# A change to a kernel

A Trainium2 kernel in raw Bass. Each change is traced through the code before it is run; then its result is given, and at the end why.

## The inputs

From the reference program:

~~~python
D_MODEL = 1024
BATCH = 1
SEQ = 512
DEPTH = 1
CHUNK = 64
Q_BLOCK = 128
MIX_WIDTH = D_MODEL
POOL_WIDTH = MIX_WIDTH // 2
POOL_WINDOWS = (2, 4, 8, 16)
POOL_GROUPS = len(POOL_WINDOWS)
POOL_GROUP_DIM = POOL_WIDTH // POOL_GROUPS
ATTN_WIDTH = MIX_WIDTH - POOL_WIDTH
DIFF_HEAD_DIM = 64
V_HEAD_DIM = 2 * DIFF_HEAD_DIM
N_DIFF_HEADS = ATTN_WIDTH // V_HEAD_DIM
IN_WIDTH = POOL_WIDTH + 3 * ATTN_WIDTH
D_FF = 2816
CONV_WIDTH = 3
ROPE_THETA = 10000.0
EPS = 1e-6
PLE_DIM = 256
ATT_HEADS = 8
ATT_HEAD_DIM = 64
KV_LATENT = 128
IDX_HEADS = 8
IDX_HEAD_DIM = 64
TOPK_MAX = 256
ATT_SCALE = ATT_HEAD_DIM ** -0.5
IDX_W_SCALE = (IDX_HEADS ** -0.5) * (IDX_HEAD_DIM ** -0.5)
REL_BUCKETS = 32
REL_MAX_DIST = 128
HG_HEADS = 4
HG_KEY_DIM = 128
HG_VAL_DIM = 128
ATT_WIDTH = ATT_HEADS * ATT_HEAD_DIM
IDX_Q_WIDTH = IDX_HEADS * IDX_HEAD_DIM
HG_KW = HG_HEADS * HG_KEY_DIM
HG_VW = HG_HEADS * HG_VAL_DIM
N_IN = sum(IN_SPLITS)
_drawn_inputs = setup_inputs
def setup_inputs(seed=0):
    out = dict(first_inputs(seed))
    for name, value in second_inputs(seed + 1).items():
        if name != "x":
            out[name + "_2"] = value
    return out
def setup_inputs(seed=0):
    import zlib
    import numpy as np
    out = dict(_drawn_inputs(seed))
    spreads = {}
    factors = {'lambda_k2': 6.949,
     'conv_b': 2.762,
     'rel_bias_2': 4.572,
     'kv_norm_g_2': 3.614,
     'kidx_norm_g_2': 3.128,
     'b_gate_2': 8.0,
     'ffn2_pre_g_2': 2.889,
     'ffn2_post_g_2': 4.305,
     'ple_pre_g_2': 18.262,
     'hgrn_lb_2': 3.087,
     'hgrn_norm_g_2': 4.877,
     'ple_post_g_2': 3.143}
    for name, (base, spread) in spreads.items():
        noise = np.random.default_rng([zlib.crc32(name.encode()), seed]).standard_normal(out[name].shape)
        drawn = base * np.exp(spread * noise) if base else spread * noise
        out[name] = __import__('jax').numpy.asarray(drawn.astype(out[name].dtype))
    for name, factor in factors.items():
        out[name] = (out[name] * factor).astype(out[name].dtype)
    return out
~~~

## The kernel

This version passes the check below. Parts that the changes do not touch are left out, as marked.

~~~python
from contextlib import ExitStack
import numpy as np
import concourse.bass as bass
from concourse import mybir
F32 = mybir.dt.float32
F32R = mybir.dt.float32r
BF16 = mybir.dt.bfloat16
I32 = mybir.dt.int32
ALU = mybir.AluOpType
ACT = mybir.ActivationFunctionType
AX_X = mybir.AxisListType.X
P = 128
T = 512
# ... lines 14 to 17 left out
QB = T // P
EPS = 1e-6
HEADS = 4
DSA_HEADS = 8
# ... lines 22 to 72 left out
def spread(first_tile, end_tile, rates):
    steps, at, end = [], first_tile * DC, end_tile * DC
# ... lines 75 to 87 left out
DSA_STEPS = DSA_HEADS * QB
# ... lines 89 to 99 left out
def _tiles(name, first, end, over=BANKS, start=0):
# ... lines 101 to 113 left out
_tiles("olat", 0, DSA_HEADS, 2, 2)
# ... lines 115 to 123 left out
AUX = {}
def _aux(*name):
    AUX[name] = len(AUX)
# ... lines 127 to 176 left out
STAT = {n: i for i, n in enumerate(
# ... lines 178 to 202 left out
def constants():
    i = np.arange(P)
    ident = np.eye(P, dtype=np.float32)
# ... lines 206 to 234 left out
def two_blocks(nc, ins, spill, bias_rows, out):
    with ExitStack() as ctx:
# ... lines 237 to 240 left out
        def placer(start, end):
            at = [start]
            def put(name, shape, dtype=F32):
# ... lines 244 to 246 left out
                assert at[0] <= end, (name, at[0] - end)
# ... lines 248 to 264 left out
        ident = keep("ident", [P, P])
# ... lines 266 to 270 left out
        inverse = keep("inverse", [P, 4 * QB])
        diagonal = keep("diagonal", [P, T])
        rstd = keep("rstd", [P, T])
# ... lines 274 to 278 left out
        small = keep("small", [P, 64])
# ... lines 280 to 286 left out
        both_g = small[:, 48:56]
        folded = small[:, 56:60]
# ... lines 289 to 302 left out
        rel = r1("rel", [32, DSA_HEADS])
        bias_slot = r1("bias_slot", [DSA_HEADS, BIAS_COLS])
# ... lines 305 to 322 left out
        ya = placer(ya_at, room_end)("ya", [P, 4, T])
        r2 = placer(room_at, ya_at)
        v2 = r2("v2", [P, QB, HEADS, P])
        r2_split = r2.at[0]
        ckv_raw = r2("ckv_raw", [P, T])
        kidx_raw = r2("kidx_raw", [P, T])
        kidx = r2("kidx", [P, T])
        widx_t = r2("widx_t", [P, T])
        wuk = r2("wuk", [P, 4, P])
        qidx = r2("qidx", [P, 4, T])
        after_scores = r2.at[0]
        t_bias = r2("t_bias", [P, 2, T])
        r2_under = placer(r2.at[0], ya_at)
        qa = r2_under("qa", [P, 2, T])
# ... lines 337 to 344 stand in the diff
        ckv = r2("ckv", [P, T])
        ckv_tok = r2("ckv_tok", [P, QB, P])
        widx = r2("widx", [P, QB, DSA_HEADS])
        wuv = r2("wuv", [P, DSA_HEADS, 64])
        tri = r2("tri", [P, P])
        score = [tri] + [r2(f"score{i}", [P, (i + 1) * P]) for i in range(1, QB)]
        best = r2("best", [P, 8])
        attn2_t = r2("attn2_t", [P, 2, T])
        olat = r2("olat", [P, 2, T])
        r3 = placer(r2_split, after_scores)
# ... lines 355 to 378 left out
        bank = [ctx.enter_context(nc.psum_tensor(f"bank{i}", [P, T], F32)) for i in range(8)]
        stat_bank = bank[7]
        def tile_bank(stage, i):
            return bank[TILE[stage, i][0]]
        def aux_bank(*name):
            return bank[BANKS + AUX[name] % AUX_BANKS]
        def tile_sem(stage, i):
            return bank_free[TILE[stage, i][0]]
        def tile_read(stage, i):
            return tile_sem(stage, i), TILE[stage, i][1] + 1
        def tile_done(stage, i):
            if stage.startswith("down"):
                return unit_done, UNIT[stage][0] + 8 * (i // 4) + 5 + i % 4
            return unit_done, UNIT[stage][0] + i + 1
        def norm_of(name):
            group, h = name[:-1], name[-1]
# ... lines 395 to 400 stand in the diff
            return aux_sem(*name), AUX[name] // AUX_BANKS + 1
        def prm(name, i=0, rows=P):
            return par[0:rows, PARAMS[name][0] + i:PARAMS[name][0] + i + 1]
        def sem(name):
            return ctx.enter_context(nc.semaphore(name))
        raw_loaded = [sem(f"raw_loaded{i}") for i in range(SLOTS)]
        unit_high = sem("unit_high")
        unit_split = sem("unit_split")
        unit_done = sem("unit_done")
        bank_free = [sem(f"bank_free{i}") for i in range(BANKS + AUX_BANKS)]
        aux_ready = sem("aux_ready")
        aux_free = [sem(f"aux_free{i}") for i in range(AUX_BANKS)]
        head_ready = sem("head_ready")
# ... lines 414 to 418 left out
        rstd_ready = sem("rstd_ready")
# ... lines 420 to 444 left out
        bias_out = sem("bias_out")
        high_done = sem("high_done")
        silu_ready = sem("silu_ready")
        product_ready = sem("product_ready")
        gate_ready = sem("gate_ready")
        hidden_ready = sem("hidden_ready")
        norm_ready = sem("norm_ready")
        relu_used = sem("relu_used")
        spill_out = [sem(f"spill_out{i}") for i in range(2)]
# ... lines 454 to 460 stand in the diff
        f_ready = sem("f_ready")
        logf_ready = sem("logf_ready")
        k_ready = sem("k_ready")
        diff_ready = sem("diff_ready")
        decay_ready = sem("decay_ready")
        qk_ready = sem("qk_ready")
        gates_loaded = [sem(f"gates_loaded{i}") for i in range(2)]
        cos_scaled = sem("cos_scaled")
        ple_open = sem("ple_open")
# ... lines 470 to 479 left out
        def _(sp):
# ... lines 481 to 515 left out
            sp.dma_start(ident[:, :], ins["c_ident"]).then_inc(const_loaded, 16)
# ... lines 517 to 524 left out
        def _(pool):
# ... lines 526 to 530 left out
            def split_units(name, start, end):
                first, size = UNIT[name][0], UNIT[name][2] * P
                loops = max(0, end - start) // SLOTS
# ... lines 534 to 538 left out
                for i in range(start, end):
# ... lines 540 to 562 left out
            pool.wait_ge(rstd_ready, STAT["kidx"] + 1)
            for a in range(DSA_STEPS + 4):
                if a < DSA_STEPS:
                    h, i = a // QB, a % QB
                    end, first_col = (i + 1) * P, (QB - 1 - i) * P
# ... lines 568 to 584 left out
        def _(pe):
            mm = nc.tensor.matmul
            def wait(pair):
                pe.wait_ge(pair[0], pair[1])
# ... lines 589 to 634 left out
            def stat_bank_free(name):
                if STAT[name]:
                    pe.wait_ge(rstd_ready, STAT[name])
# ... lines 638 to 743 left out
            def aux1(t):
                name = aux_of_tile1(t)
                dst = aux_wait(*name)
                wait(tile_read("proj1", t))
                if name[0] == "rope":
                    mm(dst[:, :], rot[:, :], unrot[:, name[1] % 2, :], start=True, stop=True).then_inc(aux_ready, 1)
                else:
# ... lines 751 to 753 left out
                    step.then_inc(aux_ready, 1)
# ... lines 755 to 774 left out
            for a in range(ATT_STEPS + 2):
# ... lines 776 to 781 left out
                if a < ATT_STEPS:
                    h, i = a // QB, a % QB
                    end = (i + 1) * P
# ... lines 785 to 790 left out
                    for dst in scores:
                        mm(dst[:, end - 64:end], neg_row[0:1, :], one_row[0:1, :], start=False,
                           stop=True).then_inc(aux_ready, 1)
# ... lines 794 to 799 left out
                if 1 <= a <= ATT_STEPS:
# ... lines 801 to 805 left out
                    step.then_inc(aux_ready, 1)
                if a < 2:
                    dst = aux_wait("bias", a)
                    cols = slice(0, T) if a == 0 else slice(T, BIAS_COLS)
                    mm(dst[0:DSA_HEADS, 0:cols.stop - cols.start], rel[:, :], onehot[:, cols], start=True,
                       stop=True).then_inc(aux_ready, 1)
                if a in POOL_AT:
# ... lines 813 to 815 left out
                    mm(dst[:, :], pool_w[:, g, :], pool_d[:, g % 2, :], start=True, stop=True).then_inc(aux_ready, 1)
                if a >= 2:
# ... lines 818 to 823 left out
                    dst = tile_bank("attn", h)
                    for j in range(i + 1):
                        step = mm(dst[:, i * P:(i + 1) * P], v1[:, j, h, :], attn_t[:, b % 2, j * P:(j + 1) * P],
                                  start=(j == 0), stop=(j == i))
                    if i == QB - 1:
                        step.then_inc(head_ready, 1)
# ... lines 830 to 851 left out
            for i in range(AUX_BANKS):
                wait(tile_read("up2", i))
            for n in range(LEAD2):
# ... lines 855 to 858 left out
                for kind, m in AFTER2[n]:
                    if kind == "stat":
                        pe.wait_ge(head_sq, 5 + (m == "kidx"))
                        stat_bank_free(m)
                        sum_columns(sq[:, int(m == "kidx"), :]).then_inc(total_ready, 1)
                    elif kind == "spread":
                        spread(m)
                    elif kind == "wturn":
                        dst = aux_wait(kind, m)
                        wait(tile_read("proj2", 2))
                        for j in range(QB):
                            step = pe.transpose(dst[:, j * 8:j * 8 + 8], widx_t[0:8, j * P:(j + 1) * P],
                                                ident[0:8, 0:8])
                        step.then_inc(aux_ready, 1)
                    elif kind == "ckvtok":
                        dst = aux_wait(kind, m)
                        pe.wait_ge(norm_ready, 1)
                        for j in range(QB):
                            step = pe.transpose(dst[:, j * P:(j + 1) * P], ckv[:, j * P:(j + 1) * P], ident[:, :])
                        step.then_inc(aux_ready, 1)
                    elif kind == "qlat":
                        dst = aux_wait(kind, m)
                        wait(tile_read("proj2", 7 + m // 2))
                        rows = slice(64 * (m % 2), 64 * (m % 2) + 64)
                        mm(dst[:, :], wuk[rows, m // 2, :], qa[rows, (m // 2) % 2, :], start=True,
                           stop=True).then_inc(aux_ready, 1)
                    elif kind == "vturn":
                        dst = aux_wait(kind, m)
                        wait(tile_read("proj2", 11 + m))
                        for j in range(QB):
                            step = pe.transpose(dst[:, j * P:(j + 1) * P], i_t[:, m % 2, j * P:(j + 1) * P],
                                                ident[:, :])
                        step.then_inc(aux_ready, 1)
                    else:
# ... lines 893 to 895 left out
                        wait(tile_read("proj2", 3 + h // 2))
                        rows = slice(64 * (h % 2), 64 * (h % 2) + 64)
                        mm(dst[:, 0:(i + 1) * P], qidx[rows, h // 2, i * P:(i + 1) * P],
                           kidx[rows, 0:(i + 1) * P], start=True, stop=True).then_inc(aux_ready, 1)
            for a in range(DSA_STEPS + 4):
                if a < DSA_STEPS:
                    h, i = a // QB, a % QB
                    end = (i + 1) * P
                    dst = aux_wait("logit", a)
                    wait(aux_read("qlat", h))
                    mm(dst[:, 0:end], qlat[:, h, i * P:end], ckv[:, 0:end], start=True,
                       stop=True).then_inc(aux_ready, 1)
# ... lines 908 to 916 stand in the diff
                    fill("proj2", FILL2[a])
                if 3 <= a < DSA_STEPS + 3:
                    b = a - 3
                    h, i = b // QB, b % QB
# ... lines 921 to 926 stand in the diff
                        step = mm(dst[:, i * P:(i + 1) * P], ckv_tok[:, j, :],
                                  attn2_t[:, b % 2, j * P:(j + 1) * P], start=(j == 0), stop=(j == i))
                    if i == QB - 1:
                        step.then_inc(head_ready, 1)
                if a >= 11 and a % 8 == 3:
                    t = (a - 11) // 8
                    dst = aux_wait("ya", t)
                    wait(tile_read("olat", 2 * t))
                    wait(tile_read("olat", 2 * t + 1))
                    for n in range(2):
                        step = mm(dst[64 * n:64 * n + 64, :], wuv[:, 2 * t + n, :], olat[:, n, :], start=True,
                                  stop=True)
                    step.then_inc(aux_ready, 1)
            fill("proj2", FILL2[GAP2])
            def hgrn_out(h):
# ... lines 942 to 946 left out
                dst = tile_bank("hgrn", h)
                for i in range(QB):
# ... lines 949 to 953 left out
                    for n, (j, pairs) in enumerate(blocks):
                        step = mm(dst[:, i * P:(i + 1) * P], v2[:, j, h, :], pairs, start=(n == 0),
                                  stop=(n == len(blocks) - 1))
                step.then_inc(head_ready, 1)
            for h in range(HEADS):
# ... lines 959 to 961 left out
                for j in range(QB):
                    cols = slice(j * P, (j + 1) * P)
                    step = mm(dst[:, cols], hk[:, s, cols], hq[:, s, cols], start=True, stop=True)
                step.then_inc(aux_ready, 1)
                for l, b in enumerate(LEVELS):
# ... lines 967 to 975 left out
                    for j, q0, n, col in pieces:
                        step = mm(dst[:, col:col + n], qk[:, e % 2, j * P:(j + 1) * P], qk[:, e % 2, q0:q0 + n],
                                  start=True, stop=True)
                    step.then_inc(aux_ready, 1)
# ... lines 980 to 985 left out
            for i, units in [(0, 1), (2, 0), (1, 1), (3, 2)] + [(i, 1) for i in range(4, 2 * DC)]:
# ... lines 987 to 989 left out
                unit_blocks(first + i, 4, tile_bank("branch", i), chunks, a_hi, a_lo, True, True,
                            ready=(act_ready, SPLIT["y"] + chunks) if i < 2 else None, units=units)
                if i == 0:
                    sum_head("hgrn", HEADS - 1)
                    aux_all_free(len(AUX))
# ... lines 995 to 1000 left out
            hidden("up3", "pre2", len(AUX))
            down("down3", 2)
            for i in range(DC):
                dst, u = tile_bank("pproj", i), UNIT["pproj"][0] + i // 4
# ... lines 1005 to 1012 left out
                for c in range(2):
                    cols = slice((2 * (i % 4) + c) * P, (2 * (i % 4) + c + 1) * P)
                    wh, wl = w_hi[:, u % SLOTS, cols], w_lo[:, u % SLOTS, cols]
                    mm(dst[:, :], wh, p_split[:, c, :], start=(c == 0), stop=False)
                    mm(dst[:, :], wh, p_split[:, 2 + c, :], start=False, stop=False)
                    step = mm(dst[:, :], wl, p_split[:, c, :], start=False, stop=(c == 1))
                step.then_inc(unit_done if i % 4 == 3 else head_ready, 1)
# ... lines 1020 to 1024 left out
        def _(act):
            fn = nc.scalar.activation
            def wait(pair):
                act.wait_ge(pair[0], pair[1])
            def unit_high_part(u, it=0, per_loop=0):
# ... lines 1030 to 1033 left out
                fn(w_hi[:, slot, 0:size], raw[:, slot, 0:size], ACT.Copy).then_inc(unit_high, 1)
# ... lines 1035 to 1058 left out
            def take_root(name, width, columns=QB):
                act.wait_ge(total_ready, SUM[name] + 1)
                fn(root[:, 0:columns], stat_bank[:, 0:columns], ACT.Sqrt, bias=prm("eps"), scale=1.0 / width).then_inc(
# ... lines 1062 to 1068 left out
            def high(c, dst):
                act.wait_ge(chunk_ready, c + 1)
                fn(dst, chunk[:, c % 2, :], ACT.Copy).then_inc(hi_ready, 1)
            def scaled_high(g, k):
                fn(a_hi[:, k, :], x[:, k, :], ACT.Copy, scale=prm(g, k)).then_inc(hi_ready, 1)
# ... lines 1074 to 1086 left out
            def keep_branch(stage, square_stage):
                for k in range(DC):
# ... lines 1089 to 1093 left out
                    fn(y[:, k, :], tile_bank(stage, k)[:, :], ACT.Copy).then_inc(tile_sem(stage, k), 1)
# ... lines 1095 to 1117 left out
            def keep_tile1(t):
# ... lines 1119 to 1125 left out
                fn(unrot[:, r % 2, :], tile_bank("proj1", t)[:, :], ACT.Copy).then_inc(tile_sem("proj1", t), 1)
            def keep_values(h):
                act.wait_ge(aux_ready, AUX["vtok", h] + 1)
                fn(v1[:, :, h, :], aux_bank("vtok", h)[:, :].rearrange("p (j d) -> p j d", j=QB),
                   ACT.Copy).then_inc(aux_sem("vtok", h), 1)
# ... lines 1131 to 1133 left out
            fn(small[:, 3:5], small[:, 1:3], ACT.Exp).then_inc(lam_exp, 1)
            for a in range(ATT_STEPS + 2):
                if a < ATT_STEPS:
                    h, i = a // QB, a % QB
                    end = (i + 1) * P
# ... lines 1139 to 1142 left out
                    for n in range(2):
                        act.wait_ge(neg_max, 2 * a + n + 1)
                        s = 2 * (a % 2) + n
                        fn(prob[:, a % 2, n, 0:end], aux_bank("score", a, n)[:, 0:end], ACT.Exp,
                           bias=small[:, 8 + s:9 + s], scale=DIFF_SCALE,
                           accum_out=small[:, 12 + s:13 + s]).then_inc(aux_sem("score", a, n), 1)
# ... lines 1149 to 1153 left out
                if 1 <= a <= ATT_STEPS:
                    act.wait_ge(aux_ready, AUX["turn", a - 1] + 1)
                    n = ((a - 1) % QB + 1) * P
                    fn(attn_t[:, (a - 1) % 2, 0:n], aux_bank("turn", a - 1)[:, 0:n], ACT.Copy).then_inc(
                        aux_sem("turn", a - 1), 1)
                if a < 2:
                    act.wait_ge(aux_ready, AUX["bias", a] + 1)
                    cols = slice(0, T) if a == 0 else slice(T, BIAS_COLS)
                    fn(bias_slot[:, cols], aux_bank("bias", a)[0:DSA_HEADS, 0:cols.stop - cols.start],
                       ACT.Copy).then_inc(aux_sem("bias", a), 1)
# ... lines 1164 to 1166 left out
                if a % 2 and a < ATT_STEPS:
                    h = a // 2
                    act.dma_start(bias_rows[h:h + 1], bias_slot[h:h + 1, :].rearrange("h (o c) -> h o c", o=1)
                                  .broadcast_to([1, P, BIAS_COLS])).then_inc(bias_out, 16)
                if a >= 2 and (a - 2) % QB == QB - 1:
                    h = (a - 2) // QB
                    act.wait_ge(head_ready, h + 1)
                    fn(o1[:, h, :], tile_bank("attn", h)[:, :], ACT.Copy).then_inc(tile_sem("attn", h), 1)
                    wait(tile_read("attn", h))
# ... lines 1176 to 1187 left out
            for k in range(DC):
# ... lines 1189 to 1192 left out
                wait(tile_read("wo", k))
# ... lines 1194 to 1197 left out
            def silu_pairs(i, it=0, per_loop=0):
                first = UNIT["up1"][0]
                for j in (i, i + 1):
# ... lines 1201 to 1208 left out
                    fn(to, product[j % 2], ACT.Copy).then_inc(high_done, 1)
# ... lines 1210 to 1215 left out
            for k in range(DC):
# ... lines 1217 to 1220 left out
                wait(tile_read("down1", k))
                fn(a_hi[:, k, :], x[:, k, :], ACT.Copy, scale=both_g[:, k:k + 1]).then_inc(hi_ready, 1)
# ... lines 1223 to 1231 left out
            def silus(stage, turn):
                first = UNIT[stage][0]
                slots = [gate, silu]
                def one(i, it=0, per_loop=0):
                    if i > 1:
                        units_done(first + 2 * i + 1, it, 2 * per_loop)
                    act.wait_ge(tile_sem(stage, 2 * i), TILE[stage, 2 * i][1] + 1 + it * (2 * per_loop // BANKS))
# ... lines 1239 to 1261 left out
            act.wait_ge(bias_out, 16 * DSA_HEADS)
# ... lines 1263 to 1266 left out
            fn(small[:, 36:40], small[:, 32:36], ACT.Sigmoid).then_inc(lam_exp, 1)
            def keep_gate(n):
# ... lines 1269 to 1271 left out
                fn(spill_slot[s % 2][:, :], tile_bank("proj2", n)[:, :], ACT.Copy).then_inc(tile_sem("proj2", n), 1)
                wait(tile_read("proj2", n))
                act.dma_start(spill[s], spill_slot[s % 2][:, :]).then_inc(spill_out[s % 2], 16)
            for n, name in enumerate(TILES2[:LEAD2]):
# ... lines 1276 to 1281 left out
                if kind in ("ckv", "kidx"):
                    wait(tile_read("proj2", n))
                    fn(sq[:, n, :], (ckv_raw, kidx_raw)[n][:, :], ACT.Square).then_inc(head_sq, 1)
                elif kind in SPILLED:
                    s = SPILLED[kind] + t
                    wait(tile_read("proj2", n))
# ... lines 1288 to 1291 left out
                for ev, m in AFTER2[n]:
# ... lines 1293 to 1298 left out
                    act.wait_ge(aux_ready, AUX[ev, m] + 1)
                    if ev == "ckvtok":
                        fn(ckv_tok[:, :, :], small_out.rearrange("p (j d) -> p j d", j=QB), ACT.Copy).then_inc(
                            aux_sem(ev, m), 1)
                    elif ev == "qlat":
                        fn(qlat[:, m, :], small_out, ACT.Copy, scale=ATT_SCALE).then_inc(aux_sem(ev, m), 1)
                    elif ev == "vturn":
                        fn(v2[:, :, m, :], small_out.rearrange("p (j d) -> p j d", j=QB), ACT.Copy).then_inc(
# ... lines 1307 to 1319 left out
                    act.wait_ge(sums_ready, h - 1)
                fn(logf[h % 2][:, :], hf[:, h % 2, :], ACT.Ln).then_inc(logf_ready, 1)
            for a in range(DSA_STEPS + 4):
                if 2 <= a < DSA_STEPS + 2:
                    b = a - 2
                    act.wait_ge(aux_ready, AUX["turn2", b] + 1)
                    n = (b % QB + 1) * P
                    fn(attn2_t[:, b % 2, 0:n], aux_bank("turn2", b)[:, 0:n], ACT.Copy).then_inc(
                        aux_sem("turn2", b), 1)
                if a < DSA_STEPS:
# ... lines 1330 to 1352 stand in the diff
                    act.dma_start(masks[:, :, :], ins["c_masks"].rearrange("p (l t) -> p l t", l=8)).then_inc(
                        const3_loaded, 16)
                    for n in range(2):
                        act.wait_ge(spill_out[n], 16 * 6)
                    for h in range(2):
                        load_forget(h)
                        load_query(h)
                if a == DSA_STEPS + 1:
                    log_forget(0)
                    log_forget(1)
            act.wait_ge(aux_ready, AUX["ya", 3] + 1)
            for h in range(HEADS):
                act.dma_start(hg[:, h, :], spill[4 + h]).then_inc(hg_loaded, 16)
            def keep_head(h):
                act.wait_ge(head_ready, HEADS + DSA_HEADS + h + 1)
                fn(oh[:, h, :], tile_bank("hgrn", h)[:, :], ACT.Copy).then_inc(tile_sem("hgrn", h), 1)
                wait(tile_read("hgrn", h))
                square_head("hgrn", h, oh)
            def keep_far_pairs(h, m):
                if h >= 2:
                    act.wait_ge(head_ready, HEADS + DSA_HEADS + h - 1)
                act.wait_ge(aux_ready, AUX["pair", h, m] + 1)
                src = aux_bank("pair", h, m)
                if m == 7:
                    fn(pair_1[:, h % 2, :, :], src[:, 0:2 * P].rearrange("p (n t) -> p n t", n=2),
                       ACT.Copy).then_inc(aux_sem("pair", h, m), 1)
                else:
                    fn(pair_2[:, h % 2, :, :], src[:, :].rearrange("p (n t) -> p n t", n=2),
                       ACT.Copy).then_inc(aux_sem("pair", h, m), 1)
            for h in range(HEADS):
                for l, b in enumerate(LEVELS):
# ... lines 1384 to 1387 left out
                    if b <= 32:
                        fn(decay[:, e % 2, :], diff[:, e % 2, :], ACT.Exp).then_inc(decay_ready, 1)
                    else:
                        split_ap = lambda ap: ap.rearrange("p (n c) -> p n c", c=2 * b)
                        to = split_ap(decay[:, e % 2, :])
                        fn(to[:, :, 0:b], split_ap(diff[:, e % 2, :])[:, :, 0:b], ACT.Exp).then_inc(decay_ready, 1)
                        fn(to[:, :, b:2 * b], split_ap(run[h % 2][:, l - 6, :])[:, :, b:2 * b],
                           ACT.Exp).then_inc(decay_ready, 1)
# ... lines 1396 to 1421 left out
            act.wait_ge(aux_ready, len(AUX))
# ... lines 1423 to 1425 left out
            for t in range(4):
                act.wait_ge(chunk_ready, SPLIT["y"] + t + 1)
                fn(a_hi[:, t, :], ya[:, t, :], ACT.Copy).then_inc(hi_ready, 1)
# ... lines 1429 to 1457 left out
            def keep_pproj(i):
                if i % 4 == 3:
                    units_done(UNIT["pproj"][0] + i // 4 + 1)
                else:
                    act.wait_ge(head_ready, 2 * HEADS + DSA_HEADS + i - i // 4 + 1)
                fn(p_proj[:, i, :], tile_bank("pproj", i)[:, :], ACT.Copy).then_inc(tile_sem("pproj", i), 1)
# ... lines 1464 to 1481 left out
            for i in range(DC + 1):
                if i < DC:
                    if i >= 2:
                        tile_finished("ple", i)
                    wait(tile_read("ple", i))
# ... lines 1487 to 1493 left out
        def _(dve):
            v = nc.vector
            steps = [0]
            def step(ins_, it=0, per_loop=0):
                steps[0] += 1
                ins_.then_inc(dve_step, 1)
                dve.wait_ge(dve_step, steps[0] + (it * per_loop if per_loop else 0))
            def wait(pair):
                dve.wait_ge(pair[0], pair[1])
            def invert(name, columns=QB):
# ... lines 1504 to 1506 left out
                v.reciprocal(inverse[:, 0:columns], root[:, 0:columns]).then_inc(inverse_ready, 1)
            def take_rstd(name, dst=rstd):
                n = STAT[name]
                dve.wait_ge(spread_ready, n + 1)
                v.tensor_copy(dst[:, :], stat_bank[:, :]).then_inc(rstd_ready, 1)
                dve.wait_ge(rstd_ready, n + 1)
            def norm_heads(group, src, g, before, hi, lo):
                invert(group, HEADS * QB)
                for h in range(HEADS):
                    c = before + h
                    name = f"{group}{h}"
                    dve.wait_ge(spread_ready, STAT[name] + 1)
# ... lines 1519 to 1522 left out
                    dve.sem_inc(rstd_ready, 1)
# ... lines 1524 to 1592 left out
            def add_tiles(stage, square_stage, split=None, folded_to=None):
                for k in range(DC):
                    splits_before(stage, k)
                    wait(tile_done(stage, k))
                    v.tensor_tensor(x[:, k, :], x[:, k, :], tile_bank(stage, k)[:, :], ALU.add).then_inc(
                        tile_sem(stage, k), 1)
# ... lines 1599 to 1610 left out
            def add_branch(name, g, src, last_read, signal, before, split=None, units={}):
                invert(name)
                dve.wait_ge(spread_ready, STAT[name] + 1)
# ... lines 1614 to 1657 left out
            v.tensor_reduce(small[:, 1:3], lam_in[:, 0:3:2, :], AX_X, ALU.add).then_inc(lam_sum, 1)
            lb = PARAMS["hgrn_lb0"][0]
            v.tensor_tensor(small[:, 32:36], par[:, lb:lb + 4], par[:, lb + 4:lb + 8], ALU.subtract).then_inc(
# ... lines 1661 to 1664 left out
            v.tensor_tensor(cos[:, :], cos[:, :], rstd[:, :], ALU.mult).then_inc(cos_scaled, 1)
            v.tensor_tensor(sin[:, :], sin[:, :], rstd[:, :], ALU.mult).then_inc(cos_scaled, 1)
            dve.wait_ge(cos_scaled, 2)
            def take_tile1(t):
# ... lines 1669 to 1672 left out
                if kind == "v":
                    if h >= 2:
                        dve.wait_ge(aux_ready, AUX["vtok", h - 2] + 1)
# ... lines 1676 to 1678 left out
                v.tensor_tensor(dst, tile_bank("proj1", t)[:, :], rstd[:, :], ALU.mult).then_inc(
                    tile_sem("proj1", t), 1)
            def rotate(t):
# ... lines 1682 to 1684 left out
                wait(tile_read("proj1", t))
                v.tensor_tensor(dst, raw_q, cos[:, :], ALU.mult)
                dve.wait_ge(aux_ready, AUX["rope", r] + 1)
# ... lines 1688 to 1694 left out
            def pool_difference(t):
                g = TILES1[t][1]
                w = WINDOWS[g]
                wait(tile_read("proj1", t))
# ... lines 1699 to 1709 left out
            def scale_pool(g):
                c = SPLIT["mix1"] + POOL_ORDER.index(g)
                dve.wait_ge(aux_ready, AUX["pool", g] + 1)
# ... lines 1713 to 1723 left out
            for a in range(ATT_STEPS + 1):
                if a < ATT_STEPS:
                    end = (a % QB + 1) * P
                    for n in range(2):
                        s = 2 * (a % 2) + n
                        dve.wait_ge(aux_ready, AUX["score", a, n] + 1)
# ... lines 1730 to 1733 left out
                if a:
                    b = a - 1
                    end, s = (b % QB + 1) * P, 2 * (b % 2)
                    wait(aux_read("score", b, 0))
                    wait(aux_read("score", b, 1))
                    if b >= 2:
                        dve.wait_ge(aux_ready, AUX["turn", b - 2] + 1)
# ... lines 1741 to 1769 left out
            dve.wait_ge(bias_out, 16 * DSA_HEADS)
# ... lines 1771 to 1777 left out
            def conv_pairs(turn, it=0, skip=0):
# ... lines 1779 to 1781 left out
                for j in range(2):
                    for n, dst in ((0, gate[:, :]), (1, product[j])):
# ... lines 1784 to 1786 left out
                        v.tensor_tensor(b[:, :], tile_bank("up1", tile)[:, :], rstd[:, :], ALU.mult).then_inc(
                            tile_sem("up1", tile), 1)
                        dve.wait_ge(tile_sem("up1", tile), TILE["up1", tile][1] + 1 + it)
# ... lines 1790 to 1822 left out
            v.tensor_tensor(folded, folded, inverse[:, 0:QB], ALU.mult).then_inc(folded_ready, 1)
# ... lines 1824 to 1827 left out
            v.tensor_tensor(inverse[:, QB:2 * QB], inverse[:, QB:2 * QB], inverse[:, 0:QB], ALU.mult).then_inc(
# ... lines 1829 to 1834 left out
            def hiddens(stage, turn):
                first = UNIT[stage][0]
                slots = [gate, silu]
                def pairs(at, it=0, skip=0, finish=()):
                    u0 = first + 4 * at
                    for j in range(2):
# ... lines 1841 to 1843 left out
                        v.tensor_tensor(slots[j][:, :], bank[g][:, :], rstd[:, :], ALU.mult).then_inc(bank_free[g], 1)
# ... lines 1845 to 1847 left out
                        v.tensor_tensor(val[:, :], bank[u][:, :], rstd[:, :], ALU.mult).then_inc(bank_free[u], 1)
# ... lines 1849 to 1889 left out
            def take_tile2(n):
# ... lines 1891 to 1898 left out
                elif kind == "qa":
                    if t >= 2:
                        dve.wait_ge(aux_ready, AUX["qlat", 2 * t - 3] + 1)
                    dst = qa[:, t % 2, :]
                elif kind == "i":
                    if t >= 2:
                        dve.wait_ge(aux_ready, AUX["vturn", t - 2] + 1)
                    dst = i_t[:, t % 2, :]
                else:
                    dst = {"ckv": ckv_raw[:, :], "kidx": kidx_raw[:, :], "widx": widx_t[:, :],
                           "qi": qidx[:, t, :]}[kind]
                v.tensor_tensor(dst, tile_bank("proj2", n)[:, :], rstd_mix[:, :], ALU.mult).then_inc(
                    tile_sem("proj2", n), 1)
            def norm_keys(name):
                n, src, dst, g = {"ckv": (0, ckv_raw, ckv, "kv_norm_g"),
                                  "kidx": (1, kidx_raw, kidx, "kidx_norm_g")}[name]
                rsqrt(name)
                wait(tile_read("proj2", n))
                v.scalar_tensor_tensor(dst[:, :], src[:, :], prm(g), rstd[:, :], ALU.mult, ALU.mult).then_inc(
# ... lines 1918 to 1926 left out
            def index_step(s):
# ... lines 1928 to 1937 left out
                if h == DSA_HEADS - 1:
                    step(v.tensor_tensor(score[i][:, i * P:], score[i][:, i * P:], tri[:, :], ALU.add))
                if i < QB - 1:
                    for _r in range(2):
                        top8(i + 1)
                    if h == DSA_HEADS - 1:
                        selected(i + 1)
            dve.wait_ge(const2_loaded, 16 * 3)
            for n in range(TILES2.index("gate0")):
                take_tile2(n)
                for ev, m in AFTER2[n]:
                    if ev == "spread":
                        norm_keys(m)
                    elif ev == "wturn":
                        dve.wait_ge(aux_ready, AUX["wturn", 0] + 1)
# ... lines 1953 to 1962 left out
            step(v.tensor_scalar(small[:, 40:44], small[:, 36:40], -1.0, 1.0, ALU.mult, ALU.add))
            def make_forget(h):
                s = h % 2
                dve.wait_ge(hf_loaded[s], 16 * (h // 2 + 1))
                v.tensor_scalar(hf[:, s, :], hf[:, s, :], small[:, 40 + h:41 + h], small[:, 36 + h:37 + h],
# ... lines 1968 to 1979 left out
                if n == 2:
                    sum_.then_inc(sums_ready, 1)
            for a in range(DSA_STEPS + 4):
                if a < DSA_STEPS:
                    h, i = a // QB, a % QB
                    end, s = (i + 1) * P, a % 2
                    dve.wait_ge(bias_mask_ready, a + 1)
                    dve.wait_ge(aux_ready, AUX["logit", a] + 1)
                    if a >= 2:
# ... lines 1989 to 2018 stand in the diff
                if a >= 11 and a % 8 == 3:
                    t = (a - 11) // 8
                    dve.wait_ge(aux_ready, AUX["ya", t] + 1)
                    step(v.tensor_copy(ya[:, t, :], aux_bank("ya", t)[:, :]))
                    dve.sem_inc(aux_sem("ya", t), 1)
                    dve.sem_inc(chunk_ready, 1)
            def make_qk(e):
                h, l = e // len(LEVELS), e % len(LEVELS)
                s, b = h % 2, LEVELS[l]
                part = lambda ap: ap.rearrange("p (n c) -> p n c", c=2 * b)
                dve.wait_ge(decay_ready, decays(h, l))
                if e >= 2:
                    dve.wait_ge(aux_ready, AUX["pair", (e - 2) // 9, (e - 2) % 9] + 1)
# ... lines 2032 to 2035 left out
            def keep_pairs(name, h, level):
                dve.wait_ge(aux_ready, AUX[name] + 1)
                view = lambda ap: ap.rearrange("p (n t) -> p n t", n=QB)
                mask = masks[:, level:level + 1, :]
                v.copy_predicated(view(pair_d[:, h % 2, :]), mask.broadcast_to([P, QB, P]),
# ... lines 2041 to 2049 left out
            for h in range(HEADS):
                for l in range(len(LEVELS)):
                    e = h * len(LEVELS) + l
                    make_qk(e)
                    if l == 1:
                        if h >= 2:
                            dve.wait_ge(head_ready, HEADS + DSA_HEADS + h - 1)
# ... lines 2057 to 2071 left out
            for t in range(4):
                dve.wait_ge(hi_ready, SPLIT["y"] + t + 1)
                v.tensor_tensor(a_lo[:, t, :], ya[:, t, :], a_hi[:, t, :].bitcast(F32), ALU.subtract).then_inc(
# ... lines 2075 to 2089 left out
            for m in range(DC):
                c = SPLIT["merged"] + m
                dve.wait_ge(gates_open, 2 * m + 2)
                for n in range(2):
                    wait(tile_done("branch", 2 * m + n))
                    v.tensor_tensor(gated[:, n, :], gates_in[:, 2 * (m % 2) + n, :],
                                    tile_bank("branch", 2 * m + n)[:, :], ALU.mult).then_inc(
                        tile_sem("branch", 2 * m + n), 1)
                    wait(tile_read("branch", 2 * m + n))
# ... lines 2099 to 2109 left out
            add_branch("postmix", "mix_post_g", y, lambda k: tile_read("out", k), x_ready, 2 * DC,
# ... lines 2111 to 2125 left out
            for k in range(DC + 1):
                if k < DC:
# ... lines 2128 to 2130 left out
                    v.tensor_tensor(slots[k % 2][:, :], tile_bank("ple", k)[:, :], rstd[:, :], ALU.mult).then_inc(
                        tile_sem("ple", k), 1)
                if k:
                    dve.wait_ge(ple_open, k)
                    wait(tile_read("pproj", k - 1))
# ... lines 2136 to 2227 left out
~~~

## The check

Each version is built for the chip and then run in the instruction-level simulator with its race detector on. The run must end, and the outputs must be finite and agree with the reference within bounds. A version can fail by a data race, a semaphore race, a deadlock, NaN or inf, wrong values, a read of memory that it has not written, or a refusal by the build. The simulator fills memory that was never written with NaN and refuses most reads of bytes that still belong to an earlier tile. The race detector takes semaphore waits and drains, with what follows from them, as order. Queue order serves between TensorE's matmuls and transposes, except in the row-tile case below; on another engine it does not order a compute instruction's write after an earlier compute instruction's read, whatever the distance. It also counts as data races, when nothing orders them, two engines on one PSUM bank and 32-partition quadrant, reads included; two matmuls from different row tiles of one tiling mode into one bank and quadrant; and two Pool instructions in which different Q7 cores both read or both write the same 16 partitions, the cores being counted from each operand's start partition. A wait on an engine's compute instruction covers its earlier compute instructions. Most reads of SBUF or PSUM bytes last written under another tensor's name are refused, padding included.

## Change 1, to the kernel above

~~~diff
--- before.py
+++ after.py
@@ -337,8 +337,7 @@
         relu = r2_under("relu", [P, 2, T])
         i_t = r2_under("i_t", [P, 2, T])
         logit = r2("logit", [P, 2, T])
-        prob2 = r2("prob2", [P, 2, T])
-        attn2 = r2("attn2", [P, 2, T])
+        prob2 = r2("prob2", [P, 4, T])
         after_steps = r2.at[0]
         qlat = r2("qlat", [P, DSA_HEADS, T])
         after_logits = r2.at[0]
@@ -395,6 +394,12 @@
             if group in ("head", "hgrn"):
                 return group, QB * int(h), bank[BANKS + int(h)]
             return name, QB * (name == "pre1"), stat_bank
+        def key_sums(h):
+            return small[:, 12 + QB * (h % 2):12 + QB * (h % 2 + 1)]
+        def key_factors(h):
+            return inverse[:, QB * (2 + h % 2):QB * (3 + h % 2)]
+        def scaled_at(h):
+            return QB * h + (7 if h < DSA_HEADS - 1 else 6)
         def aux_sem(*name):
             return aux_free[AUX[name] % AUX_BANKS]
         def aux_read(*name):
@@ -454,7 +459,9 @@
         bias_in = [sem(f"bias_in{i}") for i in range(2)]
         logit_max = sem("logit_max")
         exp2_done = sem("exp2_done")
-        attn2_ready = sem("attn2_ready")
+        sums_inverted = sem("sums_inverted")
+        factors_ready = sem("factors_ready")
+        factors_kept = sem("factors_kept")
         hq_loaded = [sem(f"hq_loaded{i}") for i in range(2)]
         hf_loaded = [sem(f"hf_loaded{i}") for i in range(2)]
         hg_loaded = sem("hg_loaded")
@@ -908,9 +915,9 @@
                 if 2 <= a < DSA_STEPS + 2:
                     b = a - 2
                     dst = aux_wait("turn2", b)
-                    pe.wait_ge(attn2_ready, b + 1)
+                    pe.wait_ge(exp2_done, b + 1)
                     for j in range(b % QB + 1):
-                        step = pe.transpose(dst[:, j * P:(j + 1) * P], attn2[:, b % 2, j * P:(j + 1) * P],
+                        step = pe.transpose(dst[:, j * P:(j + 1) * P], prob2[:, b % 4, j * P:(j + 1) * P],
                                             ident[:, :])
                     step.then_inc(aux_ready, 1)
                 if a < DSA_STEPS + 3:
@@ -921,6 +928,16 @@
                     if i == 0:
                         wait_bank("olat", h)
                         wait(aux_read("ckvtok", 0))
+                    if i == QB - 1:
+                        pe.wait_ge(sums_inverted, h + 1)
+                        if h:
+                            pe.wait_ge(factors_kept, h)
+                        else:
+                            pe.wait_ge(rstd_ready, STAT["kidx"] + 1)
+                        for j in range(QB):
+                            step = mm(stat_bank[:, j * P:(j + 1) * P], key_factors(h)[:, j:j + 1].broadcast_to([P, P]),
+                                      ident[:, :], start=True, stop=True)
+                        step.then_inc(factors_ready, 1)
                     wait(aux_read("turn2", b))
                     dst = tile_bank("olat", h)
                     for j in range(i + 1):
@@ -1330,23 +1347,17 @@
                     h, i = a // QB, a % QB
                     end = (i + 1) * P
                     act.wait_ge(logit_max, a + 1)
-                    if a >= 2:
-                        act.wait_ge(attn2_ready, a - 1)
-                    fn(prob2[:, a % 2, 0:end], logit[:, a % 2, 0:end], ACT.Exp,
+                    if a >= 4:
+                        act.wait_ge(aux_ready, AUX["turn2", a - 4] + 1)
+                    fn(prob2[:, a % 4, 0:end], logit[:, a % 2, 0:end], ACT.Exp,
                        bias=small[:, 24 + a % 2:25 + a % 2],
-                       accum_out=small[:, 26 + a % 2:27 + a % 2]).then_inc(exp2_done, 1)
+                       accum_out=key_sums(h)[:, i:i + 1]).then_inc(exp2_done, 1)
                     if i == 1 and 1 <= h < DSA_HEADS - 1:
                         act.wait_ge(bias_mask_ready, QB * h)
                         load_bias(h + 1)
                 if a:
                     for t in closed(FILL2[a - 1]):
                         keep_gate(t)
-                if 3 <= a < DSA_STEPS + 3 and (a - 3) % QB == QB - 1:
-                    h = (a - 3) // QB
-                    act.wait_ge(head_ready, HEADS + h + 1)
-                    if h >= 2:
-                        act.wait_ge(aux_ready, AUX["ya", (h - 2) // 2] + 1)
-                    fn(olat[:, h % 2, :], tile_bank("olat", h)[:, :], ACT.Copy).then_inc(tile_sem("olat", h), 1)
                 if a == 4:
                     act.dma_start(resets[:, :, :], ins["c_resets"].rearrange("p (l t) -> p l t", l=3)).then_inc(
                         const3_loaded, 16)
@@ -1989,30 +2000,31 @@
                         dve.wait_ge(exp2_done, a - 1)
                     v.tensor_tensor(logit[:, s, 0:end], aux_bank("logit", a)[:, 0:end], bias_mask[s][:, 0:end],
                                     ALU.add).then_inc(aux_sem("logit", a), 1)
-                if 1 <= a <= DSA_STEPS:
-                    r = (a - 1) % 2
-                    dve.wait_ge(exp2_done, a)
-                    step(v.reciprocal(small[:, 28 + r:29 + r], small[:, 26 + r:27 + r]))
                 if a < DSA_STEPS:
                     wait(aux_read("logit", a))
                     step(v.tensor_reduce(small[:, 6:7], logit[:, s, 0:end], AX_X, ALU.max))
                     v.tensor_scalar(small[:, 24 + s:25 + s], small[:, 6:7], -1.0, None, ALU.mult).then_inc(
                         logit_max, 1)
-                if 1 <= a <= DSA_STEPS:
-                    b = a - 1
-                    end, s = (b % QB + 1) * P, b % 2
-                    if b >= 2:
-                        dve.wait_ge(aux_ready, AUX["turn2", b - 2] + 1)
-                        dve.wait_ge(attn2_ready, b)
-                    v.tensor_scalar(attn2[:, s, 0:end], prob2[:, s, 0:end], small[:, 28 + s:29 + s], None,
-                                    ALU.mult).then_inc(attn2_ready, 1)
-                if a < DSA_STEPS:
                     dve.wait_ge(logit_max, a + 1)
+                if a and a % QB == 0 and a <= DSA_STEPS:
+                    h = a // QB - 1
+                    dve.wait_ge(exp2_done, a)
+                    if h >= 2:
+                        dve.wait_ge(factors_ready, h - 1)
+                    v.reciprocal(key_factors(h), key_sums(h)).then_inc(sums_inverted, 1)
                 if a == DSA_STEPS:
                     make_forget(0)
                     make_forget(1)
                     make_keys(0)
                     step(v.memset(pair_d[:, :, :], 0.0))
+                for h in range(DSA_HEADS):
+                    if a == scaled_at(h):
+                        dve.wait_ge(factors_kept, h + 1)
+                        dve.wait_ge(head_ready, HEADS + h + 1)
+                        if h >= 2:
+                            dve.wait_ge(aux_ready, AUX["ya", (h - 2) // 2] + 1)
+                        v.tensor_tensor(olat[:, h % 2, :], tile_bank("olat", h)[:, :], rstd[:, :],
+                                        ALU.mult).then_inc(tile_sem("olat", h), 1)
                 if a == DSA_STEPS + 2:
                     for n in range(3):
                         make_sum(0, n)
~~~

### Trace

1. Hunks in order.
 - Memory plan: `prob2` grows to `[P, 4, T]` and `attn2`, `[P, 2, T]`, goes.
 - Helpers: `key_sums(h)` is `small` columns 12–15 or 16–19. `key_factors(h)` is `inverse` columns 8–11 or 12–15. `scaled_at(h)` is a step number.
 - Semaphores: `attn2_ready` goes; `sums_inverted`, `factors_ready` and `factors_kept` come.
 - PE, turn2: the wait becomes `exp2_done`, and the source becomes `prob2[:, b % 4]`.
 - PE, olat: at `i == QB - 1`, four matmuls go into `stat_bank` (bank 7), signalling `factors_ready`.
 - ACT: exp writes `prob2[:, a % 4]` and accumulates into `key_sums`; the `olat` copy is removed.
 - DVE: the per-step reciprocal and the `attn2` multiply go. One reciprocal per head and a multiply by `rstd` into `olat` at `scaled_at(h)` come.

2. Space. `prob2` plus `attn2` held 2T + 2T columns; the new `prob2` holds 4T. `after_steps` and everything placed after it keep their offsets. This closes.

3. The `prob2` ring. ACT at a writes slot a % 4. For a = 0..3 it has no predecessor. At a = 4 it waits for `AUX["turn2", 0] + 1`, the transpose that read slot 0; at a = 31 it waits for turn2 of 27, slot 3. PE reads slot b % 4 after `pe.wait_ge(exp2_done, b + 1)`, so b = 0 needs 1 and b = 31 needs 32, and ACT emits one increment per step. Write and read are ordered both ways. At a = 4, PE's turn2(0) is issued at PE's a = 2, with no need of exp 4. This closes.

4. `logit` and its bias. DVE overwrites `logit[:, s]` from a = 2 after `dve.wait_ge(exp2_done, a - 1)`, which covers the exp of step a - 2 on the same slot. `small[:, 24 + s]` is written later in the same DVE step, so the same wait covers it. `small[:, 6:7]` is reduced through `step`, which waits. The removed `attn2` block takes no guard that these need.

5. `key_sums`. Does the exp of head 2 (a = 8) overwrite `small[:, 12:16]` before the reciprocal of head 0 has read it? DVE makes that reciprocal at a = 4, after `exp2_done` reaches 4. ACT at a = 8 waits `logit_max` 9, an increment of a later DVE compute instruction, and a wait on a compute instruction covers earlier compute ones on that engine. The reads are ordered. Whether unseen lines hold something else in columns 16–19 is left out.

6. `key_factors`. `inverse` has 4 * QB = 16 columns, so 8–15 are in bounds. DVE writes head 0's at a = 4 and signals `sums_inverted` = 1. PE reads them at b = 3 (PE's a = 6) after `pe.wait_ge(sums_inverted, 1)`. Head 2 would rewrite columns 8–11 after `factors_ready` 1. The order is sound.

7. The factor matmuls. The stationary operand is one factor column broadcast to `[P, P]`, the moving operand is `ident`, and the result is 128 columns of bank 7. Every output row t then holds the factor of token column j*P + c. Four matmuls of N = 128 fill 512 fp32, one bank, each with start and stop and no accumulation across them. For h = 0, PE waits `rstd_ready` at `STAT["kidx"] + 1`, after the last visible copy out of that bank. The matmuls of head 0 go through and `factors_ready` becomes 1.

8. Who moves the new bank 7 into `rstd`? DVE's multiply reads `rstd[:, :]`, so someone has to copy `stat_bank` there per head, and `factors_kept` is named for that. The lines that mention it are: `factors_kept = sem("factors_kept")`, PE's `pe.wait_ge(factors_kept, h)` for h ≥ 1, and DVE's `dve.wait_ge(factors_kept, h + 1)`. None of these increments it.

9. Could an increment stand in a part left out? The name is introduced by this diff, so an unchanged line cannot use it, and every changed line is in the hunks. The hunk offsets agree: the starts go 337→337, 395→394, 454→459, 908→915, 921→928, 1330→1347, 1989→2000, and the sizes -1, +6, +2, 0, +10, -6 account for each shift. No hunk is hidden between them. In the ACT hunk, where the old `olat` copy stood, nothing is added; the remaining lines go from `keep_gate(t)` straight to `if a == 4:`. The visible copier, `take_rstd`, increments `rstd_ready`, not `factors_kept`. The semaphore stays 0.

10. Run to the stop. `scaled_at(0)` = 7. DVE at a = 7 first issues its logit work and `logit_max` 8, skips the reciprocal (7 % 4 is 3), then reaches `dve.wait_ge(factors_kept, 1)`: the value is 0, so it halts. ACT finishes exp of a = 7 and waits at a = 8 for `logit_max` 9, which only DVE gives. PE goes on to logit steps as far as the aux banks allow, but turn2 of b = 8 needs `exp2_done` 9, which cannot come. Independently, PE at b = 7 (h = 1) needs `sums_inverted` 2, from DVE at a = 8, and then `factors_kept` 1. Both waits stay unmet on every schedule. The outputs are never written.

11. Does another failure come before a = 7? The early steps (exp, transpose, the factor matmuls, one reciprocal) were ordered in steps 3 to 7. PE's write of bank 7 follows the wait on `rstd_ready`; no read of it follows before the halt. The old `olat` copy on ACT is gone, so bank "olat" for head 0 has no other reader yet.

12. Remaining place: the multiply into `olat` guards its slot with `aux_ready` of "ya" and frees the bank by `tile_sem("olat", h)`, one increment each as before. Its order would be sound, but it is never reached.

13. Weighing. The ring, the sums and the bank use hold up. The missing increment of `factors_kept` is certain on every schedule, and it stops DVE at the first scaling step, before stale `rstd` could give wrong values. The forecast is a hang, whether found at the build or in the simulator.

Verdict before the run: it deadlocks (chance of passing: 2 in 100).

### Result

The version deadlocked.

~~~text
DeadlockException: Deadlock detected!
simulate(): machine quiescent with 7 timeline(s) still parked — deadlock:
  The program has branches, so an instruction said to be still to come may never run.
  Core 0: DVE is stuck at I-10643 (EventSemaphore, just before kernel.py:2026): factors_kept (Sem173) is 0 and must be >= 1. Nothing found on this core adds to it.
  Core 0: SP is stuck at I-12080 (FusedRegOps, just before kernel.py:489): unit_done (Sem106) is 176 and must be >= 177. PE I-4479 (Matmult, kernel.py:629) would add 1, but comes 63 instructions after I-4400, where PE is stuck; 59 more instructions would add to it.
  Core 0: PL is stuck at I-967 (TensorTensor, kernel.py:582): aux_free1 (Sem116) is 39 and must be >= 40. ACT I-7784 (Activation, kernel.py:1344) would add 1, but comes 2 instructions after I-7781, where ACT is stuck; 31 more instructions would add to it.
  Core 0: PE is stuck at I-4400 (EventSemaphore, just before kernel.py:920): aux_free1 (Sem116) is 39 and must be >= 40. ACT I-7784 (Activation, kernel.py:1344) would add 1, but comes 2 instructions after I-7781, where ACT is stuck; 31 more instructions would add to it.
  Core 0: ACT is stuck at I-7781 (EventSemaphore, just before kernel.py:1352): logit_max (Sem169) is 8 and must be >= 9. DVE I-10652 (TensorScalarPtr, kernel.py:2006) would add 1, but comes 5 instructions after I-10643, where DVE is stuck; 23 more instructions would add to it.
~~~

## Trying a fix

Steps 8 to 10 found this fault. DVE is stuck at kernel.py:2026 with `factors_kept` at 0, needing 1, and the message finds nothing that adds to it; ACT's `logit_max` at 8, needing 9, follows from that. ACT must copy `stat_bank` into `rstd` per head.

~~~diff
--- before.py
+++ after.py
@@ -1359,4 +1359,10 @@
                     for t in closed(FILL2[a - 1]):
                         keep_gate(t)
+                if 3 <= a < DSA_STEPS + 3 and (a - 3) % QB == QB - 1:
+                    h = (a - 3) // QB
+                    act.wait_ge(factors_ready, h + 1)
+                    if h:
+                        wait(tile_read("olat", h - 1))
+                    fn(rstd[:, :], stat_bank[:, :], ACT.Copy).then_inc(factors_kept, 1)
                 if a == 4:
                     act.dma_start(resets[:, :, :], ins["c_resets"].rearrange("p (l t) -> p l t", l=3)).then_inc(
~~~

ACT at a = 4h + 6 gives eight increments, one per head, before DVE's multiply needs them. The wait for `olat` of h - 1 guards `rstd`. PE's wait on `factors_kept` guards bank 7 between heads. Unseen uses of `small` columns 16 to 19, or of `rstd` during these steps, could still show a race, but the visible orders close. Chance of passing: 85 in 100.

The patched version passed the check.

The run confirms that the copy and its increment end the hang, with no race or wrong value behind it; the patched version was not run on a chip. The patch cures the fault and keeps the whole change. For heads 1 to 6 the `olat` wait repeats order that `logit_max` already gives. The copy need not be ACT's, as the try said it must: a DVE copy, as in `take_rstd`, would be another place.

## Why change 1 failed

The deciding fact is in the code: nothing raises `factors_kept` from 0, so a wait for 1 never ends. A chip would hang too (not run); the Trainium skill's page on debugging hangs names unsatisfiable semaphore waits among the usual causes. Before the change, DVE scaled each step into `attn2` and raised `attn2_ready` itself, and ACT's `olat` copy waited for `head_ready`, which PE raised.

The trace in hindsight. The forecast was right, and by the real cause. Step 8 decided it by listing every mention of the new semaphore and finding no increment. Step 9 closed the left-out lines, because a name new in the diff cannot stand in an unchanged line. Step 10's stops of DVE and ACT match the message.

Step 10's `exp2_done` 9 for PE is a true need, though the reported PE wait is `aux_free1`, likely an `aux_wait` in the turn2 block. Step 5 left other users of `small` columns 16–19 open, in lines left out; the patched version keeps those columns and passed, so in the simulator that doubt closes, as does the try's doubt about `rstd`.

To carry over. When a change adds a semaphore for a hand-off between engines, list its waits and increments by name, and find the instruction that moves the data from the producer's buffer into the one the consumer reads.
